# Hybrid layer: windowed sink attention beside a chunked delta-rule recurrence

A Trainium2 kernel in Tile, and a series of changes to it. Each change is traced through the code, then its result is given.

The kernel normalises the tokens, multiplies them by weight columns that `ready` splits into scaled fp16 `hi` and `lo` halves, and feeds a recurrent branch, an attention branch and output products. In the recurrent branch, `prepare` runs two `part` generators that build `AR`, `BK`, `Am`, `BT`, `VS` and `bv` for up to nine 64-token chunks, `inverse` solves 32-row triangular blocks taken from `Am`, and `chain` carries the state. `weave` interleaves these generators with projection work, each track having a list of weights and an interval. Tile pools hold the buffers, many temporaries share tags such as "L", "ld" and "BK" with one slot each, and Tile supplies the semaphores. Matmuls and transposes issued through `mm` and `tr` are kept in program order while `self.pin` is true.

## The inputs

The reference program's inputs, by name, type and shape:

~~~text
x: float32 [1, 2048, 1024]
meta_tokens: float32 [16, 1024]
norm_w: float32 [1, 1024]
w_in: float32 [1, 1024, 8576]
att_sinks: float32 [1, 16]
rk_mu: float32 [1, 3200]
rk_w0: float32 [1, 1024]
rk_w2: float32 [1, 64, 1024]
rk_a0: float32 [1, 1024]
rk_a2: float32 [1, 64, 1024]
rk_k_k: float32 [1, 1024]
rk_k_a: float32 [1, 1024]
rk_r_k: float32 [1, 16, 64]
rk_ln_w: float32 [1, 1024]
rk_ln_b: float32 [1, 1024]
w_branch_att: float32 [1, 1024, 1024]
w_branch_rwkv: float32 [1, 1024, 1024]
w_out: float32 [1, 1024, 1024]
final_norm_w: float32 [1024]
~~~

## The kernel

This version passes the check below. Parts that the changes do not touch are left out, as marked.

~~~python
import math
from contextlib import ExitStack
import numpy as np
import concourse.bass as bass
import concourse.tile as tile
from concourse import mybir
from concourse._compat import with_exitstack
F32 = mybir.dt.float32
F32R = mybir.dt.float32r
F16 = mybir.dt.float16
BF16 = mybir.dt.bfloat16
I32 = mybir.dt.int32
AF = mybir.ActivationFunctionType
ALU = mybir.AluOpType
AX = mybir.AxisListType
PSUM = bass.MemoryType.PSUM
DRAM = bass.MemoryType.DRAM
P = 128
D = 1024
KT = D // P
SEQ = 2048
META = 16
T = SEQ + META
NH = 16
C = 64
CAP = 5 * C
GC = 9
COL = {}
# ... lines 29 to 33 left out
DECAY = math.exp(-0.5)
RSQRT_MAGIC = 1597463007.0
EXPONENT = 0x7F800000
W3 = {"k": "k", "r": "r", "v": "v", "lo": "v"}
PR = {"mu_r": 0, "mu_k": 8, "mu_v": 16, "mu_lo": 24, "w0": 32, "a0": 40, "k_k": 48, "k_a": 56, "r_k": 64,
      "ln_w": 72, "ln_b": 80}
NPR = 88
class K:
    def __init__(self, tc, ins, scratch):
        self.tc, self.nc = tc, tc.nc
        self.i = ins
        self.s = scratch
        self.pin = True
    def mm(self, *a, **k):
        r = self.nc.tensor.matmul(*a, **k)
        return self.tc.keep_in_program_order(r) if self.pin else r
    def tr(self, *a):
        r = self.nc.tensor.transpose(*a)
        return self.tc.keep_in_program_order(r) if self.pin else r
    def constants(self, ctx):
        nc, tc, i = self.nc, self.tc, self.i
        c = ctx.enter_context(tc.tile_pool(name="const", bufs=1))
        self.cpool = c
        def ones(shape, name):
            t = c.tile(shape, F32, name=name, tag=name)
            nc.gpsimd.memset(t, 1.0)
            return t
        def keep(t, pattern, base, mult, op, fill=0.0):
            nc.gpsimd.affine_select(out=t, in_=t, pattern=pattern, compare_op=op, fill=fill, base=base,
                                    channel_multiplier=mult)
# ... lines 64 to 73 left out
        self.scan1 = c.tile([P, CAP], BF16, name="scan1", tag="scan1")
        nc.gpsimd.memset(self.scan1, 1.0)
        nc.gpsimd.memset(self.scan1.rearrange("p (c t) -> p c t", t=C)[:, :, 0:1], 0.0)
        self.eps = c.tile([P, 1], F32, name="eps", tag="eps")
        nc.gpsimd.memset(self.eps, 1e-6)
    def params(self):
        nc, tc, i, c = self.nc, self.tc, self.i, self.cpool
        with tc.tile_pool(name="par", bufs=1, side="right") as pool, tc.tile_pool(name="par_ps", bufs=1, space=PSUM, side="right") as pp:
            rows = pool.tile([P, P], F32, name="rows")
# ... lines 83 to 85 left out
            for n in ("w0", "a0", "k_k", "k_a", "ln_w", "ln_b"):
                nc.sync.dma_start(rows[PR[n]:PR[n] + 8], i["rk_" + n].rearrange("o (n p) -> (o n) p", p=P))
            nc.sync.dma_start(rows[PR["r_k"]:PR["r_k"] + 8], i["rk_r_k"].rearrange("o (n h) d -> (o n) (h d)", h=2))
            pt = pp.tile([P, P], F32, name="pt")
            self.tr(pt, rows, self.ident)
            self.par = c.tile([P, NPR], F32, name="par", tag="par")
            nc.vector.tensor_copy(self.par, pt[:, :NPR])
        self.mu2 = c.tile([P, 25, 2], F32, name="mu2", tag="mu2")
        nc.vector.tensor_copy(self.mu2[:, :, 0], self.par[:, 0:25])
        nc.vector.tensor_scalar(self.mu2[:, :, 1], self.par[:, 0:25], -1.0, 1.0, op0=ALU.mult, op1=ALU.add)
        self.hp = c.tile([P, 32], F32, name="hp", tag="hp")
        nc.vector.tensor_scalar(self.hp[:, 0:16], self.par[:, 32:48], 0.5, None, op0=ALU.mult)
        nc.vector.tensor_scalar(self.hp[:, 16:24], self.par[:, 56:64], 0.5, None, op0=ALU.mult)
        nc.vector.tensor_scalar(self.hp[:, 24:32], self.par[:, 56:64], -0.5, 1.0, op0=ALU.mult, op1=ALU.add)
    def pcol(self, name, p):
        return self.par[:, PR[name] + p:PR[name] + p + 1]
    def fetch(self, key):
        nc = self.nc
        name, p = key
        c0 = COL[name] + p * P
        if name in W3:
            raw = self.w3pool.tile([P, KT, P], F32, name="wraw", tag="wraw", bufs=2)
        else:
            raw = self.wpool.tile([P, KT, P], F32, name="wraw", tag="wraw", bufs=1)
        nc.sync.dma_start(raw, self.i["w_in"][0, :, c0:c0 + P].rearrange("(k p) c -> p k c", p=P))
        self.wraw[key] = raw, None, None
    def measure(self, key):
        nc = self.nc
        if key not in self.wraw:
            self.fetch(key)
        raw = self.wraw[key][0]
        sc = self.wpool.tile([P, 8], F32, name="wsc", tag="wsc", bufs=8)
        for h in range(2):
            nc.vector.tensor_reduce(sc[:, h:h + 1], raw[:, 4 * h:4 * h + 4].rearrange("p k c -> p (k c)"), axis=AX.X,
                                    op=ALU.max, apply_absolute_value=True)
        nc.vector.tensor_tensor(sc[:, 0:1], sc[:, 0:1], sc[:, 1:2], op=ALU.max)
        row = self.wdr.tile([1, P], F32, name="wm", tag="wm")
        all_ = self.wpool.tile([P, P], F32, name="wall", tag="wall", bufs=2)
        nc.sync.dma_start(row.rearrange("o p -> p o"), sc[:, 0:1])
        nc.sync.dma_start(all_, row.to_broadcast((P, P)))
        self.wraw[key] = raw, sc, all_
    def ready(self, key):
        nc = self.nc
        if key not in self.wraw or self.wraw[key][1] is None:
            self.measure(key)
        raw, sc, all_ = self.wraw.pop(key)
        e, sw, d, hd = (sc[:, j:j + 1] for j in range(2, 6))
        if key[0] in self.hd:
            hd = self.hd[key[0]][:, key[1]:key[1] + 1]
        nc.vector.tensor_reduce(e, all_, axis=AX.X, op=ALU.max)
        nc.vector.tensor_scalar(e.bitcast(I32), e.bitcast(I32), EXPONENT, None, op0=ALU.bitwise_and)
        nc.vector.tensor_scalar(e, e, 2.0 ** -64, None, op0=ALU.max)
        nc.vector.tensor_scalar(sw.bitcast(I32), e.bitcast(I32), -1.0, float((254 + 13) << 23), op0=ALU.mult,
                                op1=ALU.add)
        nc.vector.tensor_scalar(d, e, self.ud, 2.0 ** -13, op0=ALU.mult, op1=ALU.mult)
        nc.vector.tensor_scalar(hd, d, 0.5, None, op0=ALU.mult)
        pool, tag = (self.w3pool, W3[key[0]]) if key[0] in W3 else (self.wpool, "f")
        hi = pool.tile([P, KT, P], F16, name="whi", tag="whi" + tag)
        lo = pool.tile([P, KT, P], F16, name="wlo", tag="wlo" + tag)
        for k in range(0, KT, 4):
            nc.scalar.activation(hi[:, k:k + 4], raw[:, k:k + 4], AF.Copy, scale=sw)
        for k in range(0, KT, 4):
            nc.scalar.mul(raw[:, k:k + 4], raw[:, k:k + 4], sw)
        for k in range(0, KT, 4):
            nc.gpsimd.tensor_tensor(lo[:, k:k + 4], raw[:, k:k + 4], hi[:, k:k + 4], op=ALU.subtract)
        self.wready[key] = hi, lo, d, hd
    def w_in(self, name, p):
        key = name, p
        if key not in self.wready:
            self.ready(key)
        return self.wready.pop(key)
    def proj(self, out, w, c0, c1):
        hi, lo = w[:2]
        n = 0
        for k in range(KT):
            for a, b in ((hi, self.uh), (hi, self.ul), (lo, self.uh)):
                self.mm(out, lhsT=a[:, k], rhs=b[:, k, c0:c1], start=(n == 0), stop=(n == 3 * KT - 1))
                n += 1
            if k < KT - 1:
                yield c1 - c0
    def u_scale(self, ctx):
        nc, tc, i = self.nc, self.tc, self.i
        pool = ctx.enter_context(tc.tile_pool(name="u", bufs=1))
        self.uh = pool.tile([P, KT, 2 + T], F16, name="uh", tag="uh")
        self.ul = pool.tile([P, KT, 2 + T], F16, name="ul", tag="ul")
        self.ud = pool.tile([P, 1], F32, name="ud", tag="ud")
        self.hd = {n: self.cpool.tile([P, 8], F32, name="hd", tag="hd" + n) for n in ("ga", "gr")}
    def make_u(self):
        nc, tc, i = self.nc, self.tc, self.i
        p1, p2, ps = self.u1, self.u2, self.ups
        nw = p1.tile([P, D], F32, name="nw")
        nc.sync.dma_start(nw, i["norm_w"].to_broadcast((P, D)))
        sc = p1.tile([P, 4], F32, name="usc")
        e, us = sc[:, 1:2], sc[:, 2:3]
        nc.vector.tensor_reduce(sc[:, 0:1], nw, axis=AX.X, op=ALU.max, apply_absolute_value=True)
        nc.vector.tensor_scalar(e.bitcast(I32), sc[:, 0:1].bitcast(I32), EXPONENT, None, op0=ALU.bitwise_and)
        nc.vector.tensor_scalar(e, e, 2.0 ** -60, None, op0=ALU.max)
        nc.vector.tensor_scalar(us.bitcast(I32), e.bitcast(I32), -1.0, float((254 + 9) << 23), op0=ALU.mult, op1=ALU.add)
        nc.vector.tensor_scalar(self.ud, e, 2.0 ** -9, None, op0=ALU.mult)
# ... lines 185 to 187 left out
        for b in range(SEQ // P):
            jobs.append((i["x"][0, b * P:(b + 1) * P, :], P, 2 + META + b * P))
        def turn(x, n, c0):
            for g in range(2):
                pt = ps.tile([P, 4, P], F32, name="pt", tag="pt")
                for k in range(4):
                    kk = 4 * g + k
                    self.tr(pt[:, k, :n], x[:n, kk * P:(kk + 1) * P], self.ident[:n, :n])
                h = self.uh[:, 4 * g:4 * g + 4, c0:c0 + n]
                nc.scalar.activation(h, pt[:, :, :n], AF.Copy, scale=us)
                nc.vector.scalar_tensor_tensor(self.ul[:, 4 * g:4 * g + 4, c0:c0 + n], pt[:, :, :n], us, h, op0=ALU.mult,
                                               op1=ALU.subtract)
        ahead = []
        for src, n, c0 in jobs:
            x = p2.tile([P, D], F32, name="x", tag="x", bufs=6)
            nc.sync.dma_start(x[:n], src)
            sq = p2.tile([P, D], F32, name="sq", tag="sq")
            ss = p2.tile([P, 1], F32, name="ss", tag="ss", bufs=4)
# ... lines 206 to 216 left out
    def mus(self, w, idx, pool):
        t = pool.tile([P, 2], F32, name="mus", tag="mus", bufs=8)
        self.nc.vector.tensor_scalar(t, self.mu2[:, idx, :], w[2], None, op0=ALU.mult)
        return t
    def mix(self, z, pz, n, pad, mu):
        nc = self.nc
        if pad:
            nc.gpsimd.memset(z[:, 0:pad], 0.0)
        nc.scalar.activation(z[:, pad:pad + n], pz[:, 2:2 + n], AF.Identity, scale=mu[:, 1:2])
        nc.vector.scalar_tensor_tensor(z[:, pad:pad + n], pz[:, 1:1 + n], mu[:, 0:1], z[:, pad:pad + n], op0=ALU.mult,
                                       op1=ALU.add)
    def span(self, c, n):
        if c == 0:
            return 0, META + (n - 1) * C, C - META
        return META + (c - 1) * C, META + (c + n - 1) * C, 0
    def first(self, pairs, fills, outer):
# ... lines 233 to 237 left out
        with ExitStack() as ctx:
            self.wpool = ctx.enter_context(tc.tile_pool(name="w", bufs=2))
            self.wdr = ctx.enter_context(tc.tile_pool(name="wd", bufs=4, space=DRAM))
            right = ctx.enter_context(ExitStack())
            self.p3 = right.enter_context(tc.tile_pool(name="r3", bufs=2, side="right"))
            self.w3pool = right.enter_context(tc.tile_pool(name="w3", bufs=1, side="right"))
            lo = self.lo = self.p3.tile([P, (T + C - META)], F32, name="lo", tag="lo", bufs=1)
            with ExitStack() as c2:
                self.u1 = c2.enter_context(tc.tile_pool(name="u1", bufs=1))
                self.u2 = c2.enter_context(tc.tile_pool(name="u2", bufs=2))
                self.ups = c2.enter_context(tc.tile_pool(name="ups", bufs=3, space=PSUM))
                pq = c2.enter_context(tc.tile_pool(name="uq", bufs=3, space=PSUM))
# ... lines 250 to 257 left out
                def project(nm, c, n):
                    if nm not in w:
                        w[nm] = self.w_in(nm, 0)
                    pz = pq.tile([P, 512], F32, name="pz", tag="pz")
# ... lines 262 to 265 left out
                    else:
                        yield from self.proj(pz[:, :n - c], w[nm], 2 + c, 2 + n)
                        t = self.u2.tile([P, 512], F32, name="t", tag="t")
# ... lines 269 to 297 left out
                while now:
                    for _ in now.pop(0):
                        pass
                nc.scalar.activation(lo[0:64], lo[0:64], AF.Tanh)
            self.p2 = ctx.enter_context(tc.tile_pool(name="r2", bufs=2))
            self.dr = ctx.enter_context(tc.tile_pool(name="rd", bufs=2, space=DRAM))
            self.pq = ctx.enter_context(tc.tile_pool(name="rq", bufs=2, space=PSUM))
            self.px = ctx.enter_context(tc.tile_pool(name="rx", bufs=1, space=PSUM))
            self.pa = right.enter_context(tc.tile_pool(name="ra", bufs=3, space=PSUM, side="right"))
# ... lines 307 to 310 left out
            queue = list(fills)
            for n, p in enumerate(pairs):
                queue.insert(n * (len(fills) + len(pairs) - 3) // len(pairs), ("gr", p))
            steps = self.fill_steps(queue)
            n4 = len(groups)
            total = 4 * (len(queue) - min(len(fills), 3))
            done = 0
            prev = done_chain = None
            for s in range(len(todo) + 1):
                filler, work = [], 0
                tracks = []
                if done_chain is not None:
                    tracks.append((self.norm(done_chain), [1, 1], *((0.01, 0.1) if s == len(todo) else (0.08, 0.3))))
                    done_chain = None
                if prev is not None:
                    a, b = (0.1, 0.6) if s == len(todo) else (0.3, 1.0)
                    tracks.append((self.chain(prev), self.chain_stages(prev), a, b))
                    done_chain = prev
                if s == len(todo):
                    right.close()
                    tracks.append((self.begin(outer), [1] * (4 + 2), 0.1, 0.6))
                    tracks.append((self.norm(prev), [1, 1], 0.6 + 0.03, 0.6 + 0.1))
                    self.br = self.branches(outer)
                    filler = [steps, self.units(4 * KT)]
                    work = (4 * len(queue) - done) * KT * 512 + 4 * KT * 768
                else:
                    p, gi = todo[s]
                    g = {"p": p, "gi": gi, "chunks": groups[gi], "g0": groups[gi][0][0],
                         "gn": sum(n for _, n in groups[gi]), "z": z}
                    nxt = todo[s + 1][0] if gi == n4 - 1 and s + 1 < len(todo) else None
                    tracks.append((self.prepare(g), [1] * 17, 0.0, 0.45))
                    tracks.append((self.inverse(g), [8] + [1] * 32, 0.45, 1.0))
                    upto = (total - 3) * (s + 1) // len(todo) if s + 1 < len(todo) else total
                    if gi == 0:
                        upto = max(upto, 4 * (queue.index(("gr", p)) + 1))
                    upto = max(done, upto)
                    n = upto - done
                    done = upto
                    work = n * KT * 512
                    proj = None
                    if s + 1 < len(todo):
                        p2, g2 = todo[s + 1]
                        proj = p2, groups[g2]
                        work += sum(3 * KT * (c * C + 2) for _, c in groups[g2])
                    soon = todo[s + 2][0] if gi == n4 - 2 and s + 2 < len(todo) else None
                    filler = [self.mixed(steps, n, proj, nxt, w3, z, soon)]
                self.weave(filler, work, tracks)
                if s < len(todo):
                    w3 = self.w3next
                    prev = g
    def units(self, n):
        for _ in range(n):
            next(self.br)
            yield 768
    def mixed(self, steps, n, proj, nxt, w3, z, soon):
        self.w3next = w3
        a = max(n - 1, (n + 1) // 2)
        if nxt is not None:
            self.ready(("k", nxt))
# ... lines 370 to 373 left out
        for j in range(n + 1):
# ... lines 375 to 379 left out
            if j < n:
                for _ in range(KT):
                    yield next(steps)
            if nxt is not None and j < 3:
                (self.ready, self.measure, self.ready)[j](("rvv"[j], nxt))
            if soon is not None and j in (1, 2):
                self.measure(("kr"[j - 1], soon))
    def weave(self, filler, work, tracks):
        due = []
        for t, (gen, weights, a, b) in enumerate(tracks):
# ... lines 390 to 405 left out
    def w3(self, p):
        r = {}
        for n, (nm, mun) in enumerate((("k", "mu_k"), ("r", "mu_r"), ("v", "mu_v"))):
            w = self.w_in(nm, p)
            r[nm] = w, self.mus(w, PR[mun] + p, self.wpool)
        return r
    def projections(self, p, grp, w3, z):
        for c, n in grp:
            a, b, pad = self.span(c, n)
            for nm in "krv":
                w, mu = w3[nm]
                pz = self.pq.tile([P, 512], F32, name="pz", tag="pz")
                yield from self.proj(pz[:, :b - a + 2], w, a, b + 2)
                zt = self.p3.tile([P, CAP], F32, name="z" + nm, tag="z" + nm, bufs=3)
                self.mix(zt, pz, b - a, pad, mu)
                z[nm, p, c] = zt
                yield b - a + 2
    def fill_steps(self, tiles):
        nc = self.nc
        for n, (nm, m) in enumerate(tiles):
            w = self.w_in(nm, m)
            d, hd = w[2:]
            for s in range(4):
# ... lines 429 to 432 left out
                pz = self.pq.tile([P, 512], F32, name="pz", tag="pz")
                yield from self.proj(pz, w, c0, c0 + 512)
                t = self.wpool.tile([P, 512], F32, name="ft", tag="ft")
# ... lines 436 to 443 left out
    def prepare(self, g):
        nc, tc, i, p2, px = self.nc, self.tc, self.i, self.p2, self.px
        p, g0, gn, z, lo = g["p"], g["g0"], g["gn"], g["z"], self.lo
        if g["gi"] == 0:
            lw = self.lw = self.p3.tile([P, P], F32, name="lw", tag="lw")
            nc.sync.dma_start(lw[0:64], i["rk_w2"][0, :, p * P:(p + 1) * P])
            nc.sync.dma_start(lw[64:128], i["rk_a2"][0, :, p * P:(p + 1) * P])
            S = self.S[p] = p2.tile([P, P], F32, name="S", tag="S")
            nc.gpsimd.memset(S, 0.0)
        lw = self.lw
        AR = g["AR"] = p2.tile([P, GC, 2, C], F32, name="AR", tag="AR")
        Am = g["Am"] = p2.tile([P, GC, 2, P], F32, name="Am", tag="Am")
        BT = g["BT"] = p2.tile([P, GC, P], F32, name="BT", tag="BT")
        VS = g["VS"] = p2.tile([P, GC, P], F32, name="VS", tag="VS")
        bv = g["bv"] = p2.tile([P, GC * C], F32, name="bv", tag="bv")
        DC = g["DC"] = p2.tile([P, GC], F32, name="DC", tag="DC")
        sq = self.p3.tile([P, GC * C], F32, name="sq", tag="BK", bufs=1)
        off = 0
        blocks = []
        for c, n in g["chunks"]:
            w = n * C
            nc.scalar.activation(sq[:, off:off + w], z["k", p, c][:, :w], AF.Square, scale=self.pcol("k_k", p))
            blocks += [off + min(b, w - P) for b in range(0, w, P)]
            off += w
        parts = [self.part(g, c, n) for c, n in g["chunks"]]
        nb = 2 * len(blocks)
        pa = self.pa.tile([P, 512], F32, name="pa", tag="aux")
        for j, b in enumerate(blocks):
            for r in (0, 64):
                self.mm(pa[r:r + 64, 2 * j:2 * j + 2], lhsT=sq[:, b + r:b + r + 64], rhs=self.two, start=True, stop=True)
        y = self.p3.tile([P, 10], F32, name="yn", tag="yn")
        nc.vector.tensor_scalar(y[:, :nb], pa[:, :nb], 1e-24, None, op0=ALU.max)
        self.rsqrt_small(y[:, :nb], 0.0, p2)
        g["y"] = [y[:, :nb - 4], y[:, nb - 4:nb]]
        yield
        for j in (0, 0, 0, 0, 0, 1, 1, 0, 0, 0, 1, 1, 1, 1, 1, 1):
            next(parts[j], None)
            yield
    def heads(self, out, v, w, tags):
        for j in range(0, w, 2 * P):
            nb = min(2, -(-(w - j) // P))
            x = self.p3.tile([P, CAP], F32, name="hx", tag=tags.pop(0), bufs=1)
            x = x[:, :nb * P].rearrange("p (b c) -> p b c", c=C)
            self.nc.scalar.copy(x, v[:, j // 64:j // 64 + 2 * nb].unsqueeze(2).to_broadcast((P, 2 * nb, C)))
            for n in range(nb):
                b = min(j + n * P, w - P)
                self.tr(out[:, b:b + P], x[:, 2 * n:2 * n + 2].rearrange("p b c -> p (b c)"), self.ident)
    def part(self, g, c, n):
        nc, tc, i, p2, px = self.nc, self.tc, self.i, self.p2, self.px
        p, g0, z, lo, lw = g["p"], g["g0"], g["z"], self.lo, self.lw
        AR, Am, BT, VS, bv, DC = (g[nm] for nm in ("AR", "Am", "BT", "VS", "bv", "DC"))
        cg = c - g0
        w = n * C
        v3 = lambda t: t[:, :w].rearrange("p (c t) -> p c t", t=C)
        zk, zr, zv = (z[nm, p, c] for nm in "krv")
        def tmp(nm, bufs=1):
            return self.p3.tile([P, CAP], F32, name=nm, tag=nm, bufs=bufs)
        pa = self.pa.tile([P, 512], F32, name="pa", tag="aux")
        self.mm(pa[:, :w], lhsT=lw[0:64], rhs=lo[0:64, c * C:c * C + w], start=True, stop=True)
        ld = tmp("ld")
        nc.scalar.activation(ld[:, :w], pa[:, :w], AF.Tanh, bias=self.hp[:, p:p + 1], scale=0.5)
        nc.gpsimd.tensor_scalar(ld[:, :w], ld[:, :w], -0.5 * DECAY, -0.5 * DECAY, op0=ALU.mult, op1=ALU.add)
        L = tmp("L")
        nc.vector.tensor_tensor_scan(L[:, :w], self.scan1[:, :w], ld[:, :w], 0.0, op0=ALU.mult, op1=ALU.add)
        Dt = self.p3.tile([P, CAP // C, C + 1], F32, name="Dt", tag="Dt", bufs=1)
        nc.gpsimd.memset(Dt[:, :, 0:1], 1.0)
        nc.scalar.activation(Dt[:, :n, 1:C + 1], v3(L), AF.Exp)
        nc.vector.tensor_copy(DC[:, cg:cg + n].unsqueeze(2), Dt[:, :n, C:C + 1])
        Di = tmp("Di")
        nc.scalar.activation(Di[:, :w], L[:, :w], AF.Exp, scale=-1.0)
        yield
        pa = self.pa.tile([P, 512], F32, name="pa", tag="aux")
        self.mm(pa[:, :w], lhsT=lw[64:128], rhs=lo[64:128, c * C:c * C + w], start=True, stop=True)
        ta = tmp("ta")
        nc.scalar.activation(ta[:, :w], pa[:, :w], AF.Tanh, bias=self.hp[:, 8 + p:9 + p], scale=0.5)
        kp = tmp("kp")
        nc.gpsimd.tensor_scalar(kp[:, :w], ta[:, :w], self.hp[:, 16 + p:17 + p], self.hp[:, 24 + p:25 + p],
                                op0=ALU.mult, op1=ALU.add)
        nc.gpsimd.tensor_scalar(ta[:, :w], ta[:, :w], 0.5, 0.5, op0=ALU.mult, op1=ALU.add)
        yield
        pa = self.pa.tile([P, 512], F32, name="pa", tag="aux")
        self.heads(pa, g["y"][c > g0], w, ["L", "BK"])
        y = tmp("L")
        nc.vector.scalar_tensor_tensor(y[:, :w], zk[:, :w], self.pcol("k_k", p), pa[:, :w], op0=ALU.mult,
                                       op1=ALU.mult)
        nc.vector.tensor_tensor(kp[:, :w], kp[:, :w], zk[:, :w], op=ALU.mult)
        BK = self.p3.tile([P, CAP // C, 2, C], F32, name="BK", tag="BK", bufs=1)
        nc.vector.tensor_tensor(BK[:, :n, 0, :], v3(kp), v3(Di), op=ALU.mult)
        nc.gpsimd.tensor_tensor(ta[:, :w], ta[:, :w], Di[:, :w], op=ALU.mult)
        nc.vector.tensor_tensor(BK[:, :n, 1, :], v3(y), v3(ta), op=ALU.mult)
        nc.vector.scalar_tensor_tensor(AR[:, cg:cg + n, 0, :], v3(y), -1.0, Dt[:, :n, 0:C], op0=ALU.mult,
                                       op1=ALU.mult)
        nc.gpsimd.tensor_tensor(AR[:, cg:cg + n, 1, :], v3(zr), Dt[:, :n, 1:C + 1], op=ALU.mult)
        t = tmp("ld")
        nc.vector.scalar_tensor_tensor(t[:, :w], zr[:, :w], self.pcol("r_k", p), kp[:, :w], op0=ALU.mult,
                                       op1=ALU.mult)
        yield
        for c1 in range(0, n, 4):
            c2 = min(n, c1 + 4)
            pt = self.pa.tile([P, 4, P], F32, name="pt", tag="aux")
            for j in range(c1, c2):
                self.tr(pt[0:64, j - c1, :], zv[:, j * C:(j + 1) * C], self.ident)
            nc.scalar.copy(VS[0:64, cg + c1:cg + c2, :], pt[0:64, :c2 - c1, :])
        yield
        nb = -(-w // P)
        pa = self.pa.tile([P, 512], F32, name="pa", tag="aux")
        for j in range(nb):
            b = min(j * P, w - P)
            for r in (0, 64):
                self.mm(pa[r:r + 64, 2 * j:2 * j + 2], lhsT=t[:, b + r:b + r + 64], rhs=self.two, start=True, stop=True)
        bn = self.p3.tile([P, 6], F32, name="bn", tag="bn")
        nc.vector.tensor_copy(bn[:, :2 * nb], pa[:, :2 * nb])
        yield
        for c1 in range(0, n, 4):
            c2 = min(n, c1 + 4)
            pt = self.pa.tile([P, 4, P], F32, name="pt", tag="aux")
            for j in range(c1, c2):
                self.tr(pt[:, j - c1, :], BK[:, j], self.ident)
            nc.scalar.copy(BT[:, cg + c1:cg + c2, :], pt[:, :c2 - c1, :])
        yield
        pa = self.pa.tile([P, 512], F32, name="pa", tag="aux")
        self.heads(pa, bn, w, ["L", "ld"])
        nc.vector.tensor_tensor(bv[:, cg * C:cg * C + w], pa[:, :w], zv[:, :w], op=ALU.mult)
        nc.gpsimd.tensor_scalar(bv[:, cg * C:cg * C + w], bv[:, cg * C:cg * C + w], self.pcol("ln_b", p), None,
                                op0=ALU.add)
        yield
        for c1 in range(0, n, 4):
            c2 = min(n, c1 + 4)
            m = c2 - c1
            pA = [self.pa.tile([P, 4, P], F32, name="pA", tag="aux") for _ in range(2)]
            for j in range(c1, c2):
                for h in range(2):
                    hs = slice(64 * h, 64 * h + 64)
                    self.mm(pA[h][:, j - c1, :], lhsT=BK[hs, j], rhs=AR[hs, cg + j], start=True, stop=True)
            for h in range(2):
                nc.vector.tensor_tensor(Am[:, cg + c1:cg + c2, h, :], pA[h][:, :m, :],
                                        self.mA.unsqueeze(1).to_broadcast((P, m, P)), op=ALU.mult)
    def inverse(self, g):
        nc, p2, gn, Am = self.nc, self.p2, g["gn"], g["Am"]
        n = 4 * gn
        Q = P // n
        W = -(-32 // Q)
        d1 = self.dr.tile([4 * GC, 32, 32], F32, name="d1", tag="d1")
        d2 = self.dr.tile([4 * GC, 32, 32], F32, name="d2", tag="d2")
        TM = g["TM"] = p2.tile([P, 2 * GC, C], F32, name="TM", tag="TM")
        ni = 2 * gn
        for b in range(2):
            nc.sync.dma_start(d1[b * ni:b * ni + ni].rearrange("c s t -> s c t"),
                              Am[64 + 32 * b:96 + 32 * b, :gn, :, 32 * b:32 * b + 32].rearrange("s c h t -> s (c h) t"))
        M = self.p3.tile([P, 32, 32], F32, name="M", tag="M", bufs=1)
        Y = self.p3.tile([P, 11, 32], F32, name="Y", tag="Y", bufs=1)[:, :W]
        X = self.p3.tile([P, 11 * 31], F32, name="X", tag="X", bufs=1)
        for q in range(Q):
            nc.sync.dma_start(M[q * n:(q + 1) * n], d1[:n])
        nc.sync.dma_start(Y, self.i["unit"][Q - 3, :, :W * 32].rearrange("p (w t) -> p w t", t=32))
        yield
        r = slice(0, Q * n)
        for j in range(31):
            m, k = j // Q + 1, 31 - j
            x = X[r, :m * k].rearrange("p (m k) -> p m k", k=k)
            nc.vector.tensor_tensor(x, Y[r, :m, j:j + 1].to_broadcast((Q * n, m, k)),
                                    M[r, j:j + 1, j + 1:32].to_broadcast((Q * n, m, k)), op=ALU.mult)
            nc.vector.tensor_tensor(Y[r, :m, j + 1:32], Y[r, :m, j + 1:32], x, op=ALU.add)
            yield
        for q in range(Q):
            w = -(-(32 - q) // Q)
            nc.sync.dma_start(d2[:n, q::Q, :], Y[q * n:(q + 1) * n, :w])
        nc.gpsimd.memset(TM[32:64, :ni, 0:32], 0.0)
        for r0, b, c0 in ((0, 0, 0), (96, 1, 0), (32, 1, 32)):
            nc.sync.dma_start(TM[r0:r0 + 32, :ni, c0:c0 + 32], d2[b * ni:b * ni + ni].rearrange("c s t -> s c t"))
    def chain_stages(self, g):
        return [1] * (3 * -(-g["gn"] // 8)) + [1, 1, 2] * g["gn"]
    def chain(self, g):
        nc, p2, px = self.nc, self.p2, self.px
        p, g0, gn, Am, TM, AR, VS, BT, DC, bv = (g[n] for n in ("p", "g0", "gn", "Am", "TM", "AR", "VS", "BT", "DC", "bv"))
        S = self.S[p]
        ni = 2 * gn
        for c1 in range(0, ni, 16):
            c2 = min(ni, c1 + 16)
            pt = px.tile([P, 16, 32], F32, name="pt", tag="tr")
            for j in range(c1, c2):
# ... lines 625 to 627 left out
            pt = px.tile([P, 16, 32], F32, name="pt", tag="tr")
# ... lines 629 to 633 left out
            pt = px.tile([P, 16, 32], F32, name="pt", tag="tr")
# ... lines 635 to 639 left out
        for cg in range(gn):
            SD = p2.tile([P, P], F32, name="SD", tag="SD")
            with self.tc.high_priority():
                nc.scalar.mul(SD, S, DC[:, cg:cg + 1])
            G = px.tile([P, P], F32, name="G", tag="G")
# ... lines 645 to 649 left out
            R = p2.tile([64, P], F32, name="R", tag="R")
# ... lines 651 to 653 left out
            X2 = px.tile([P, 192], F32, name="X2", tag="X2")
# ... lines 655 to 676 left out
            if ca % 8 == 0:
                yt = g["yt"] = p2.tile([P, 4, 2, C], F32, name="yt", tag="yt", bufs=1)
                bs = g["bs"] = p2.tile([P, 8, 8], F32, name="bs", tag="bs")
# ... lines 680 to 687 left out
    def norm(self, g):
# ... lines 689 to 692 left out
        th = self.wpool.tile([P, 512], F32, name="th", tag="ft")
        nc.sync.dma_start(th, self.s["gr"][p * P:(p + 1) * P, c0:c0 + 512])
        pt = px.tile([P, 4, P], F32, name="pt", tag="tr")
# ... lines 696 to 707 left out
    def rsqrt_small(self, v, eps, pool):
        nc = self.nc
        n = v.shape[1]
        w = pool.tile([P, 4, 16], F32, name="rs", tag="rs")
        a, y, t = (w[:, j, :n] for j in range(3))
        yi = w[:, 1, :n].bitcast(I32)
        nc.vector.tensor_scalar(a, v, eps, None, op0=ALU.add)
        nc.vector.tensor_scalar(yi, a.bitcast(I32), -0.5, RSQRT_MAGIC, op0=ALU.mult, op1=ALU.add)
        for it in range(3):
            nc.vector.tensor_tensor(t, y, y, op=ALU.mult)
            nc.vector.scalar_tensor_tensor(t, t, -0.5, a, op0=ALU.mult, op1=ALU.mult)
            nc.vector.scalar_tensor_tensor(v if it == 2 else y, t, 1.5, y, op0=ALU.add, op1=ALU.mult)
    def attention(self, ctx):
        nc, tc, i = self.nc, self.tc, self.i
        N, NB = 256, 2
        p1 = ctx.enter_context(tc.tile_pool(name="a1", bufs=1))
        p2 = ctx.enter_context(tc.tile_pool(name="a2", bufs=2))
        pss = ctx.enter_context(tc.tile_pool(name="ass", bufs=1, space=PSUM))
        pst = ctx.enter_context(tc.tile_pool(name="ast", bufs=1, space=PSUM))
        mc = p1.tile([P, P], F32, name="mc")
# ... lines 728 to 730 left out
        mp = p1.tile([P, P], F32, name="mp")
        nc.vector.tensor_scalar(mp, mc, -1.0, 1.0, op0=ALU.mult, op1=ALU.add)
        mqf = p1.tile([P, P], F32, name="mqf")
# ... lines 734 to 736 left out
        mq = p1.tile([P, 4, P], I32, name="mq")
        for h in range(4):
            nc.vector.tensor_copy(mq[:, h, :], mqf)
        neg = p1.tile([P, P], F32, name="neg")
        nc.gpsimd.memset(neg, -1e30)
        mz = p1.tile([P, P], I32, name="mz")
        nc.gpsimd.memset(mqf[:, P - META:P], 0.0)
        nc.vector.tensor_copy(mz, mqf)
        sink = p1.tile([P, NH], F32, name="sink")
        nc.sync.dma_start(sink, i["att_sinks"].to_broadcast((P, NH)))
        sinks = p1.tile([P, 4, 2, 2], F32, name="sinks")
        nc.vector.tensor_copy(sinks, sink.rearrange("p (q a e) -> p q e a", a=2, e=2))
        def tables(x0, n):
            cs = p2.tile([P, 2, N], F32, name="cs", tag="cs")
            nc.sync.dma_start(cs[:, :, :n], i["rope"][:, :, x0:x0 + n].rearrange("a p c -> p a c"))
            return cs
        def rope_load(src, r0, m, c0, n, tag):
            raw, rot = (p2.tile([P, m, N], F32, name=tag + str(j), tag=tag + str(j), bufs=1) for j in range(2))
            raw, rot = raw[:, :, :n], rot[:, :, :n]
            x = src[r0:r0 + m * P, c0:c0 + n].rearrange("(m p) c -> p m c", p=P)
            nc.sync.dma_start(raw, x)
            for a in range(4):
                b = 32 * (a ^ 1)
                nc.sync.dma_start(rot[32 * a:32 * a + 32], x[b:b + 32])
            return raw, rot
        def rope(raw, rot, cs):
            m, n = raw.shape[1:]
            cos, sin = (cs[:, a:a + 1, :n].to_broadcast((P, m, n)) for a in range(2))
            nc.gpsimd.tensor_tensor(raw, raw, cos, op=ALU.mult)
            nc.vector.tensor_tensor(rot, rot, sin, op=ALU.mult)
            nc.gpsimd.tensor_tensor(raw, raw, rot, op=ALU.add)
        halves = [(h, slice(64 * h, 64 * h + 64), slice(64 - 64 * h, 128 - 64 * h)) for h in range(2)]
        def keys(a, n, cs, kh, kl, vt, first):
            k = rope_load(self.s["ka"], 0, 1, a, n, "lk")
            vT = p2.tile([P, N], F32, name="vT", tag="vT")
# ... lines 772 to 789 left out
            pt = pst.tile([P, 4, P], F32, name="pt", tag="pt", bufs=2)
# ... lines 791 to 793 left out
        def both(a, b):
            for _ in zip(a, b):
                yield
            next(b, None)
        def window(seg, last):
            kh, kl = (p2.tile([P, 2, P + N], F32R, name=nm, tag=nm) for nm in ("kh", "kl"))
            vt = p2.tile([P, 1 + NB, P], F32, name="vt", tag="vt")
# ... lines 801 to 811 left out
        def queries(seg, quad, w):
            c0, r0 = seg * N, quad * 2 * P
            x = rope_load(self.s["q"], r0, 2, c0, N, "lq")
            yield
            rope(*x, w[3])
            yield
            q = p2.tile([P, 2, 2, N], F32R, name="qs", tag="qs")
            for h, r, r2 in halves:
                nc.scalar.copy(q[r, :, h, :], x[0][r])
                nc.gpsimd.tensor_tensor(q[r2, :, h, :], x[0][r], q[r, :, h, :].bitcast(F32), op=ALU.subtract)
            yield q
        def gate(seg, quad):
            c0, r0 = seg * N, quad * 2 * P
            g = p2.tile([P, 2, N], F32, name="g", tag="g", bufs=3)
            nc.sync.dma_start(g, self.s["ga"][r0:r0 + 2 * P, c0:c0 + N].rearrange("(t p) c -> p t c", p=P))
            return g
        def scores(it):
# ... lines 829 to 832 left out
            s = pss.tile([P, 4, 2 * P], F32, name="s", tag="s")
# ... lines 834 to 839 left out
            m = it["m"] = p2.tile([P, 4, P], F32, name="m", tag="m", bufs=4)
# ... lines 841 to 845 left out
            st = p2.tile([P, 20], F32, name="st", tag="st", bufs=3)
# ... lines 847 to 856 left out
        def normalise(it):
            m = it["m"]
            sm, es, rc = it["st"]
            nc.vector.tensor_tensor(sm, sm, es, op=ALU.add)
            nc.vector.reciprocal(rc, sm)
            nc.vector.tensor_tensor(m, m, rc.unsqueeze(2).to_broadcast((P, 4, P)), op=ALU.mult)
        def turn(it):
            pt = pst.tile([P, 4, P], F32, name="pt", tag="pt", bufs=2)
            for j in range(4):
                self.tr(pt[:, j, :], it["m"][:, j, :], self.ident)
            pp = it["pp"] = p2.tile([P, 4, P], F32, name="pp", tag="pp")
            pc = it["pc"] = p2.tile([P, 4, P], F32, name="pc", tag="pc")
            nc.vector.tensor_tensor(pc, pt, mc.unsqueeze(1).to_broadcast((P, 4, P)), op=ALU.mult)
            nc.vector.tensor_tensor(pp, pt, mp.unsqueeze(1).to_broadcast((P, 4, P)), op=ALU.mult)
        def values(it):
            vt, bb = it["w"][2], it["bb"]
            kvs = slice(64 * (it["quad"] // 2), 64 * (it["quad"] // 2) + 64)
            o = pst.tile([P, 2, P], F32, name="o", tag="o")
# ... lines 875 to 938 left out
    def load_split(self, src, shape, name, pool, bufs):
        nc = self.nc
        raw = self.bpools[-1].tile(shape, F32, name="raw", tag="raw", bufs=4 if len(self.bpools) == 2 else 1)
        nc.sync.dma_start(raw, src)
        hi = pool.tile(shape, F32R, name=name + "h", tag=name + "h", bufs=bufs)
        lo = pool.tile(shape, F32R, name=name + "l", tag=name + "l", bufs=bufs)
        def split():
            nc.scalar.copy(hi, raw)
            (nc.gpsimd if name == "x" else nc.vector).tensor_tensor(lo, raw, hi.bitcast(F32), op=ALU.subtract)
        return hi, lo, split
    def load_x(self, src, s):
        r, splits = [], []
        pool = self.bpools[self.nx % 2]
        self.nx += 1
        for h in range(2):
            hi, lo, split = self.load_split(src[h * 512:h * 512 + 512, s * 256:s * 256 + 256].rearrange("(k p) c -> p k c", p=P),
                                     [P, 4, 256], "x", pool, 2)
            splits.append(split)
            r += [(hi[:, k], lo[:, k]) for k in range(4)]
        return r, splits
    def load_w(self, m, name):
        w = self.i[name][0]
        if name == "w_out":
            src = w[m * P:(m + 1) * P, :].rearrange("p (k c) -> p k c", c=P)
        else:
            src = w[:, m * P:(m + 1) * P].rearrange("(k p) c -> p k c", p=P)
        early = m < 4
        return self.load_split(src, [P, KT, P], "w", self.bpools[0 if early else 1], 4 if early else 8 - 4)
    def product(self, out, pairs):
        n, last = 0, 3 * len(pairs) - 1
        for (ah, al), (bh, bl) in pairs:
            for a, b in ((ah, bh), (ah, bl), (al, bh)):
                self.mm(out, lhsT=a, rhs=b, start=(n == 0), stop=(n == last))
                n += 1
            yield
    def begin(self, outer):
        nc, tc = self.nc, self.tc
        self.bpools = [outer.enter_context(tc.tile_pool(name="b1", bufs=2, side="right"))]
        self.bq = outer.enter_context(tc.tile_pool(name="bq", bufs=3, space=PSUM, side="right"))
# ... lines 978 to 991 left out
    def branches(self, outer):
# ... lines 993 to 997 left out
        for nm, nxt, gate, dst in (("rw", "w_branch_att", "mr", "mg"), ("att", "w_out", "ma", "mm")):
            for s in range(n):
                cs = slice(s * 256, s * 256 + 256)
                for m in range(8):
# ... lines 1002 to 1007 left out
                    if m % 2 == 0:
                        rs = lambda t, m=m: t[m * P:(m + 2) * P, cs].rearrange("(j p) c -> p j c", p=P)
                        g = p1.tile([P, 2, 256], F32, name="g", tag="g")
                        nc.sync.dma_start(g, rs(self.s[gate]))
                        if nm == "att":
                            r = p2.tile([P, 2, 256], F32, name="r", tag="r")
                            nc.sync.dma_start(r, rs(self.s["mg"]))
                    pz = pq.tile([P, 256], F32, name="pz", tag="pz")
# ... lines 1016 to 1040 left out
    def output(self, ctx, out):
        nc, tc, i = self.nc, self.tc, self.i
        p1 = ctx.enter_context(tc.tile_pool(name="o1", bufs=1))
        p2 = ctx.enter_context(tc.tile_pool(name="o2", bufs=2))
        pq = ctx.enter_context(tc.tile_pool(name="oq", bufs=2, space=PSUM))
        fw = p1.tile([P, D], F32, name="fw")
# ... lines 1047 to 1049 left out
        for b in range(SEQ // P):
# ... lines 1051 to 1058 left out
            xr = p2.tile([P, D], F32, name="xr", tag="xr")
            nc.sync.dma_start(xr, i["x"][0, rows, :])
            pz = pq.tile([P, 2, 512], F32, name="po", tag="po")
# ... lines 1062 to 1067 left out
            ss = p2.tile([P, 1], F32, name="ss", tag="ss")
# ... lines 1069 to 1073 left out
SCRATCH = {n: D for n in ("q", "ga", "gr", "ma", "mr", "att", "rw", "mg", "mm")}
@with_exitstack
def hybrid(ctx: ExitStack, tc: tile.TileContext, ins, out):
    dp = ctx.enter_context(tc.tile_pool(name="dram", bufs=1, space=DRAM))
    s = {}
    for n, rows in list(SCRATCH.items()) + [("ka", P), ("va", P)]:
        s[n] = dp.tile([rows, SEQ if n in SCRATCH else T], F32, name="s_" + n, tag="s_" + n)
    k = K(tc, ins, s)
    k.constants(ctx)
    with ExitStack() as c2:
# ... lines 1084 to 1088 left out
        k.bpools.append(c2.enter_context(tc.tile_pool(name="b2", bufs=2)))
# ... lines 1090 to 1101 left out
def rope_tables():
    inv = (1.0 / (np.float32(10000.0) ** (np.arange(32, dtype=np.float32) / np.float32(32)))).astype(np.float32)
    ang = np.arange(T, dtype=np.float32)[None, :] * inv[:, None]
    cos, sin = np.cos(ang).astype(np.float32), np.sin(ang).astype(np.float32)
    return np.stack([np.tile(cos, (4, 1)), np.concatenate([-sin, sin, -sin, sin])]).astype(np.float32)
_INS = ["x", "meta_tokens", "norm_w", "w_in", "att_sinks", "rk_mu", "rk_w0", "rk_w2", "rk_a0", "rk_a2", "rk_k_k",
        "rk_k_a", "rk_r_k", "rk_ln_w", "rk_ln_b", "w_branch_att", "w_branch_rwkv", "w_out", "final_norm_w"]
def extra_inputs():
    unit = np.zeros((2, P, 352), np.float32)
    for j, (q, n) in enumerate(((3, 36), (4, 32))):
        for r in range(q * n):
            for i in range(-(-32 // q)):
                if q * i + r // n < 32:
                    unit[j, r, 32 * i + q * i + r // n] = 1.0
    return {"rope": rope_tables(), "unit": unit}
def kernel(**inputs):
# ... lines 1118 to 1123 left out
    for name, a in given.items():
        arrays[f"in_{name}"] = a
        args[name] = nc.dram_tensor(f"in_{name}", a.shape, mybir.dt.from_np(a.dtype), kind="ExternalInput").ap()
    out = nc.dram_tensor("out", (SEQ, D), F32, kind="ExternalOutput").ap()
# ... lines 1128 to 1132 left out
~~~

## The check

Each version is built for the chip and then run in the instruction-level simulator with its race detector on. The run must end, and the outputs must be finite and agree with the reference within bounds. A version can fail by a data race (a PSUM bank conflict among them), a semaphore race, a deadlock, NaN or inf, wrong values, a read of memory that it has not written, or a refusal by the build. The simulator fills memory that was never written with NaN and refuses most reads of bytes that still belong to an earlier tile. Tile gives a tile its slot at its first write; tiles of one tag take their slots in the order in which the code first writes them, while other ready work may be reordered; a deadlock over slots is found when the kernel is built.

## Change 1, to the kernel above

~~~diff
--- before.py
+++ after.py
@@ -115,10 +115,10 @@
             self.fetch(key)
         raw = self.wraw[key][0]
         sc = self.wpool.tile([P, 8], F32, name="wsc", tag="wsc", bufs=8)
-        for h in range(2):
-            nc.vector.tensor_reduce(sc[:, h:h + 1], raw[:, 4 * h:4 * h + 4].rearrange("p k c -> p (k c)"), axis=AX.X,
+        for h in range(4):
+            nc.vector.tensor_reduce(sc[:, h:h + 1], raw[:, 2 * h:2 * h + 2].rearrange("p k c -> p (k c)"), axis=AX.X,
                                     op=ALU.max, apply_absolute_value=True)
-        nc.vector.tensor_tensor(sc[:, 0:1], sc[:, 0:1], sc[:, 1:2], op=ALU.max)
+        nc.vector.tensor_reduce(sc[:, 0:1], sc[:, 0:4], axis=AX.X, op=ALU.max)
         row = self.wdr.tile([1, P], F32, name="wm", tag="wm")
         all_ = self.wpool.tile([P, P], F32, name="wall", tag="wall", bufs=2)
         nc.sync.dma_start(row.rearrange("o p -> p o"), sc[:, 0:1])
@@ -338,7 +338,7 @@
                     g = {"p": p, "gi": gi, "chunks": groups[gi], "g0": groups[gi][0][0],
                          "gn": sum(n for _, n in groups[gi]), "z": z}
                     nxt = todo[s + 1][0] if gi == n4 - 1 and s + 1 < len(todo) else None
-                    tracks.append((self.prepare(g), [1] * 17, 0.0, 0.45))
+                    tracks.append((self.prepare(g), [1, 1] + [1] * 16, 0.0, 0.45))
                     tracks.append((self.inverse(g), [8] + [1] * 32, 0.45, 1.0))
                     upto = (total - 3) * (s + 1) // len(todo) if s + 1 < len(todo) else total
                     if gi == 0:
@@ -476,18 +476,22 @@
         self.rsqrt_small(y[:, :nb], 0.0, p2)
         g["y"] = [y[:, :nb - 4], y[:, nb - 4:nb]]
         yield
-        for j in (0, 0, 0, 0, 0, 1, 1, 0, 0, 0, 1, 1, 1, 1, 1, 1):
+        for j in (0, 0, 0, 0, 0, 1, 1, 0, 0, 0, 0, 1, 1, 1, 1, 1, 1):
             next(parts[j], None)
             yield
-    def heads(self, out, v, w, tags):
+    def spread(self, v, w, tags):
+        r = []
         for j in range(0, w, 2 * P):
             nb = min(2, -(-(w - j) // P))
             x = self.p3.tile([P, CAP], F32, name="hx", tag=tags.pop(0), bufs=1)
             x = x[:, :nb * P].rearrange("p (b c) -> p b c", c=C)
             self.nc.scalar.copy(x, v[:, j // 64:j // 64 + 2 * nb].unsqueeze(2).to_broadcast((P, 2 * nb, C)))
-            for n in range(nb):
-                b = min(j + n * P, w - P)
-                self.tr(out[:, b:b + P], x[:, 2 * n:2 * n + 2].rearrange("p b c -> p (b c)"), self.ident)
+            r += [x[:, 2 * n:2 * n + 2].rearrange("p b c -> p (b c)") for n in range(nb)]
+        return r
+    def heads(self, out, x, w):
+        for j, xj in enumerate(x):
+            b = min(j * P, w - P)
+            self.tr(out[:, b:b + P], xj, self.ident)
     def part(self, g, c, n):
         nc, tc, i, p2, px = self.nc, self.tc, self.i, self.p2, self.px
         p, g0, z, lo, lw = g["p"], g["g0"], g["z"], self.lo, self.lw
@@ -520,23 +524,24 @@
         nc.gpsimd.tensor_scalar(kp[:, :w], ta[:, :w], self.hp[:, 16 + p:17 + p], self.hp[:, 24 + p:25 + p],
                                 op0=ALU.mult, op1=ALU.add)
         nc.gpsimd.tensor_scalar(ta[:, :w], ta[:, :w], 0.5, 0.5, op0=ALU.mult, op1=ALU.add)
-        yield
+        nc.gpsimd.tensor_tensor(ta[:, :w], ta[:, :w], Di[:, :w], op=ALU.mult)
+        hx = self.spread(g["y"][c > g0], w, ["L", "BK"])
+        yield
+        nc.vector.tensor_tensor(kp[:, :w], kp[:, :w], zk[:, :w], op=ALU.mult)
+        t = tmp("ld")
+        nc.vector.scalar_tensor_tensor(t[:, :w], zr[:, :w], self.pcol("r_k", p), kp[:, :w], op0=ALU.mult,
+                                       op1=ALU.mult)
         pa = self.pa.tile([P, 512], F32, name="pa", tag="aux")
-        self.heads(pa, g["y"][c > g0], w, ["L", "BK"])
+        self.heads(pa, hx, w)
         y = tmp("L")
         nc.vector.scalar_tensor_tensor(y[:, :w], zk[:, :w], self.pcol("k_k", p), pa[:, :w], op0=ALU.mult,
                                        op1=ALU.mult)
-        nc.vector.tensor_tensor(kp[:, :w], kp[:, :w], zk[:, :w], op=ALU.mult)
         BK = self.p3.tile([P, CAP // C, 2, C], F32, name="BK", tag="BK", bufs=1)
         nc.vector.tensor_tensor(BK[:, :n, 0, :], v3(kp), v3(Di), op=ALU.mult)
-        nc.gpsimd.tensor_tensor(ta[:, :w], ta[:, :w], Di[:, :w], op=ALU.mult)
         nc.vector.tensor_tensor(BK[:, :n, 1, :], v3(y), v3(ta), op=ALU.mult)
         nc.vector.scalar_tensor_tensor(AR[:, cg:cg + n, 0, :], v3(y), -1.0, Dt[:, :n, 0:C], op0=ALU.mult,
                                        op1=ALU.mult)
         nc.gpsimd.tensor_tensor(AR[:, cg:cg + n, 1, :], v3(zr), Dt[:, :n, 1:C + 1], op=ALU.mult)
-        t = tmp("ld")
-        nc.vector.scalar_tensor_tensor(t[:, :w], zr[:, :w], self.pcol("r_k", p), kp[:, :w], op0=ALU.mult,
-                                       op1=ALU.mult)
         yield
         for c1 in range(0, n, 4):
             c2 = min(n, c1 + 4)
@@ -553,6 +558,7 @@
                 self.mm(pa[r:r + 64, 2 * j:2 * j + 2], lhsT=t[:, b + r:b + r + 64], rhs=self.two, start=True, stop=True)
         bn = self.p3.tile([P, 6], F32, name="bn", tag="bn")
         nc.vector.tensor_copy(bn[:, :2 * nb], pa[:, :2 * nb])
+        hx = self.spread(bn, w, ["L", "ld"])
         yield
         for c1 in range(0, n, 4):
             c2 = min(n, c1 + 4)
@@ -562,7 +568,7 @@
             nc.scalar.copy(BT[:, cg + c1:cg + c2, :], pt[:, :c2 - c1, :])
         yield
         pa = self.pa.tile([P, 512], F32, name="pa", tag="aux")
-        self.heads(pa, bn, w, ["L", "ld"])
+        self.heads(pa, hx, w)
         nc.vector.tensor_tensor(bv[:, cg * C:cg * C + w], pa[:, :w], zv[:, :w], op=ALU.mult)
         nc.gpsimd.tensor_scalar(bv[:, cg * C:cg * C + w], bv[:, cg * C:cg * C + w], self.pcol("ln_b", p), None,
                                 op0=ALU.add)
@@ -578,6 +584,8 @@
             for h in range(2):
                 nc.vector.tensor_tensor(Am[:, cg + c1:cg + c2, h, :], pA[h][:, :m, :],
                                         self.mA.unsqueeze(1).to_broadcast((P, m, P)), op=ALU.mult)
+            if c2 < n:
+                yield
     def inverse(self, g):
         nc, p2, gn, Am = self.nc, self.p2, g["gn"], g["Am"]
         n = 4 * gn
~~~

The change splits `heads` into `spread` and a transpose step, moves several products within `part`, adds a `yield` between blocks of `Am`, and reduces `measure` in quarters. Two things are to be checked: whether `hx` tiles held across yields in tags "L", "ld" and "BK" always free their slots without a circular wait, and whether the steps of `prepare` equal its weights and exhaust both parts.

`spread` opens one `hx` per 256 columns. In stage two the "L" slot was last read by the `Di` `Exp` and "BK" by the `sq` matmuls; stage three's `heads` reads both copies before `y` and `BK` are written. The copies of `bn` hold "L" and, at five chunks, "ld" until stage seven, so part 1's `ld` and `L` wait for part 0's transposes. The pinned PE work of `prepare` between the copies and those is two matmuls on `lw` and `lo` and the `BK` transposes; none reads part 1's `ld` or `L`. The waiting `pa` holds one of three "aux" slots and two rotate, so no circle closes. `y[:, nb - 4:nb]` gives part 1 two blocks, hence only "L".

`part` has seven fixed yields, plus one at `c2 < n` for five chunks: nine advances for part 0, eight for part 1. The tuple holds nine zeros and eight ones; with the opening yield that is 18, matching `[1, 1] + [1] * 16`. `kp` and `ta` still take one factor each, and four reductions cover all eight `k`.

Verdict: it passes the check.

Result: the version passed the check.

## Change 2, on top of change 1

~~~diff
--- before.py
+++ after.py
@@ -144,10 +144,11 @@
         lo = pool.tile([P, KT, P], F16, name="wlo", tag="wlo" + tag)
         for k in range(0, KT, 4):
             nc.scalar.activation(hi[:, k:k + 4], raw[:, k:k + 4], AF.Copy, scale=sw)
-        for k in range(0, KT, 4):
-            nc.scalar.mul(raw[:, k:k + 4], raw[:, k:k + 4], sw)
-        for k in range(0, KT, 4):
-            nc.gpsimd.tensor_tensor(lo[:, k:k + 4], raw[:, k:k + 4], hi[:, k:k + 4], op=ALU.subtract)
+        nc.scalar.mul(raw[:, 0:4], raw[:, 0:4], sw)
+        for k in range(4, KT, 2):
+            nc.vector.scalar_tensor_tensor(lo[:, k:k + 2], raw[:, k:k + 2], sw, hi[:, k:k + 2], op0=ALU.mult,
+                                           op1=ALU.subtract)
+        nc.gpsimd.tensor_tensor(lo[:, 0:4], raw[:, 0:4], hi[:, 0:4], op=ALU.subtract)
         self.wready[key] = hi, lo, d, hd
     def w_in(self, name, p):
         key = name, p
@@ -338,7 +339,7 @@
                     g = {"p": p, "gi": gi, "chunks": groups[gi], "g0": groups[gi][0][0],
                          "gn": sum(n for _, n in groups[gi]), "z": z}
                     nxt = todo[s + 1][0] if gi == n4 - 1 and s + 1 < len(todo) else None
-                    tracks.append((self.prepare(g), [1, 1] + [1] * 16, 0.0, 0.45))
+                    tracks.append((self.prepare(g), [1] * 17, 0.0, 0.45))
                     tracks.append((self.inverse(g), [8] + [1] * 32, 0.45, 1.0))
                     upto = (total - 3) * (s + 1) // len(todo) if s + 1 < len(todo) else total
                     if gi == 0:
~~~

The change computes half of `lo` in `ready` with a fused vector operation on unscaled `raw`, and gives the `prepare` track a list of seventeen weights. Two things are to be checked: whether the two halves of `lo` together hold `raw` times `sw` minus `hi` for every `k`, and whether the weights let `weave` run every step of `prepare` before `inverse` reads `Am`.

`KT` is 8. `nc.scalar.mul(raw[:, 0:4], raw[:, 0:4], sw)` scales the lower half, from which GpSimd subtracts `hi`. The vector loop takes `k` of 4 and 6, whose `raw` stays unscaled, and applies `sw` once itself. The slices 0:4, 4:6 and 6:8 cover `lo`, so this place holds.

`prepare` yields once before its loop and once per entry of a 17-entry tuple, 18 steps. A track's list has one weight per step: `inverse` has 32 yields and a tail, and gets `[8] + [1] * 32`. Seventeen weights therefore let `inverse` start before the last `next(parts[1], None)` of `prepare`. Part 1 has had 2 + 5 = 7 advances by then and rests at the yield after `bv`.

Its eighth advance writes part 1's columns of `Am`. `inverse` copies `Am[64 + 32 * b:96 + 32 * b, :gn, :, ...]` into `d1`, those columns included. Pool "r2" opens after "u2" closes, so the unwritten bytes still belong to earlier tiles such as `x`, and the read is refused. A chip would compute on stale data.

Verdict: it reads memory that it has not written, or goes out of bounds.

Result: the version read memory that it had not written, or went out of bounds.

~~~text
RuntimeError: Attempt to read data for sbuf tensor Am_1439 (id: 141) accessed memory that's potentially conflicting with
  - x_894 (line 203, id: 103)
  - x_959 (line 203, id: 109)
~~~

## Change 3, to the kernel above

~~~diff
--- before.py
+++ after.py
@@ -526,10 +526,8 @@
         y = tmp("L")
         nc.vector.scalar_tensor_tensor(y[:, :w], zk[:, :w], self.pcol("k_k", p), pa[:, :w], op0=ALU.mult,
                                        op1=ALU.mult)
-        nc.vector.tensor_tensor(kp[:, :w], kp[:, :w], zk[:, :w], op=ALU.mult)
         BK = self.p3.tile([P, CAP // C, 2, C], F32, name="BK", tag="BK", bufs=1)
         nc.vector.tensor_tensor(BK[:, :n, 0, :], v3(kp), v3(Di), op=ALU.mult)
-        nc.gpsimd.tensor_tensor(ta[:, :w], ta[:, :w], Di[:, :w], op=ALU.mult)
         nc.vector.tensor_tensor(BK[:, :n, 1, :], v3(y), v3(ta), op=ALU.mult)
         nc.vector.scalar_tensor_tensor(AR[:, cg:cg + n, 0, :], v3(y), -1.0, Dt[:, :n, 0:C], op0=ALU.mult,
                                        op1=ALU.mult)
~~~

The change removes the in-place multiplications of `kp` by `zk` and of `ta` by `Di` from the third stage of `part`. Two things are to be checked: whether `kp` carries its factor `zk` when `BK` and `t` are formed from it, and whether `ta` carries its factor `Di` when it is multiplied by `y` into `BK`.

`kp` is made in the second stage from `ta` with the scalars `self.hp[:, 16 + p:17 + p]` and `self.hp[:, 24 + p:25 + p]`. That is only the gain on the key; `zk` does not enter it. The removed vector line was the one place in `part` where `kp` met `zk`. `BK[:, :n, 0, :]` now becomes gain times `Di`, and `t` becomes `zr` times `r_k` times gain. The key itself is missing from the state update and from the bonus that `bn` and `bv` carry.

`ta` ends the second stage as `0.5 * tanh + 0.5`. `BK[:, :n, 1, :]` then takes `v3(y)` times this bare gate. `AR[:, cg:cg + n, 0, :]` still carries `Dt`, the exponential of `L`, so its product with `BK` in `Am` needs the inverse decay `Di` to leave a difference of two `L` values. Without it every entry from `BK[:, :n, 1, :]` is damped by the decay since the chunk's start.

Every tile is still written and read in order, so the build and run proceed, and `Am`, `BT` and `bv` deliver wrong numbers to the output.

Verdict: it gives wrong values.

Result: the version gave wrong values.

~~~text
output 0 (1, 2048, 1024): relative error 1.070e+00 (under 2e-2 is asked for); farthest at (0, 261, 389): 2.969578742980957 for -2.837268114089966
~~~

## Change 4, on top of change 1

~~~diff
--- before.py
+++ after.py
@@ -144,10 +144,11 @@
         lo = pool.tile([P, KT, P], F16, name="wlo", tag="wlo" + tag)
         for k in range(0, KT, 4):
             nc.scalar.activation(hi[:, k:k + 4], raw[:, k:k + 4], AF.Copy, scale=sw)
-        for k in range(0, KT, 4):
-            nc.scalar.mul(raw[:, k:k + 4], raw[:, k:k + 4], sw)
-        for k in range(0, KT, 4):
-            nc.gpsimd.tensor_tensor(lo[:, k:k + 4], raw[:, k:k + 4], hi[:, k:k + 4], op=ALU.subtract)
+        nc.scalar.mul(raw[:, 0:4], raw[:, 0:4], sw)
+        for k in range(4, KT, 2):
+            nc.vector.scalar_tensor_tensor(lo[:, k:k + 2], raw[:, k:k + 2], sw, hi[:, k:k + 2], op0=ALU.mult,
+                                           op1=ALU.subtract)
+        nc.gpsimd.tensor_tensor(lo[:, 0:4], raw[:, 0:4], hi[:, 0:4], op=ALU.subtract)
         self.wready[key] = hi, lo, d, hd
     def w_in(self, name, p):
         key = name, p
~~~

The change leaves the upper half of `raw` unscaled in `ready` and computes that half of `lo` with a fused multiply and subtract on the vector engine. Two things are to be checked: whether the fused form gives the same residual against `hi` as scaling first, and whether the slices written by the two engines cover `lo` exactly with no later reader needing scaled `raw`.

`sw` is built from `e`, which `EXPONENT` reduces to a bare power of two, by subtracting its bits from `(254 + 13) << 23`; `sw` is thus a power of two as well. Multiplying `raw` by it changes only the exponent, and VectorE computes in fp32. The product in `scalar_tensor_tensor` equals what `nc.scalar.mul` would have stored, and `hi`, made with the same `sw`, is subtracted from that same number before the write to fp16.

`KT` is 8, so `range(4, KT, 2)` gives slices 4:6 and 6:8, and GpSimd writes 0:4: each column of `lo` is written once. The in-place scaling touches `raw[:, 0:4]` alone, so the vector engine applies `sw` exactly once to the rest. Both `hi` activations read `raw` ahead of that scaling in the code, and Tile keeps the order of a read and a later overwrite. `self.wraw.pop(key)` has dropped `raw`, while `self.wready[key]` keeps `hi, lo, d, hd`, and `proj` takes only `w[:2]`. Nothing reached through the key needs scaled `raw`.

Verdict: it passes the check.

Result: the version passed the check.

## Change 5, on top of change 4

~~~diff
--- before.py
+++ after.py
@@ -537,8 +537,10 @@
         y = tmp("L")
         nc.vector.scalar_tensor_tensor(y[:, :w], zk[:, :w], self.pcol("k_k", p), pa[:, :w], op0=ALU.mult,
                                        op1=ALU.mult)
+        nc.vector.tensor_tensor(kp[:, :w], kp[:, :w], zk[:, :w], op=ALU.mult)
         BK = self.p3.tile([P, CAP // C, 2, C], F32, name="BK", tag="BK", bufs=1)
         nc.vector.tensor_tensor(BK[:, :n, 0, :], v3(kp), v3(Di), op=ALU.mult)
+        nc.gpsimd.tensor_tensor(ta[:, :w], ta[:, :w], Di[:, :w], op=ALU.mult)
         nc.vector.tensor_tensor(BK[:, :n, 1, :], v3(y), v3(ta), op=ALU.mult)
         nc.vector.scalar_tensor_tensor(AR[:, cg:cg + n, 0, :], v3(y), -1.0, Dt[:, :n, 0:C], op0=ALU.mult,
                                        op1=ALU.mult)
~~~

The change adds, around the allocation of `BK` in `part`, an in-place multiplication of `kp` by `zk` and one of `ta` by `Di`. Two things are to be checked: whether `kp` holds exactly one factor of `zk` when `BK` is formed, and whether `ta` holds exactly one factor of `Di` when it is multiplied by `y`.

The third stage already opens with `kp` times `zk` in place and forms `t` from that. The added vector line multiplies again, so `BK[:, :n, 0, :]` carries `zk` squared. This fault alone gives wrong values, but it lands in rows 0 to 63 of `Am`, which `inverse` does not load.

The second stage already ends `ta` with its factor `Di`. The added GpSimd line applies `Di` again before `BK[:, :n, 1, :]` is formed, so rows 64 to 127 of `Am` carry `Di` squared. Against the `Dt` in `AR` one factor cancels, and entry `M[s, s + 1]` keeps an unpaired `exp(-L)` at `s`. `ld` at `Tanh` zero is -0.303 per token, so `-L` is 0.303 times the position in the chunk.

In `inverse`, `Y` at column `j` holds products of such entries. In the second 32-row block, step `j` of the loop multiplies `j + 1` of them along the diagonal; at step 30 positions 33 to 63 sum to 1488, an exponent of 451. fp32 overflows at 88.7, and the `y` and gate factors would have to average below exp(-11) per entry to hold that back, so `X` becomes nonfinite before any output is compared.

Verdict: it produces NaN or inf.

Result: the version produced NaN or inf.

~~~text
NonfiniteError: X_1757 has 4 nonfinite elements, 0.04357298474945533%
~~~
